# A change to a kernel

A Trainium2 kernel in raw Bass. Each change is traced through the code before it is run; then its result is given, and at the end why.

## The inputs

From the reference program:

~~~python
D_MODEL = 1024
BATCH = 1
SEQ = 512
DEPTH = 2
DEC_BATCH = 8
DEC_SEQ = 4
PAST_LEN = 4096
PAGE_SIZE = 128
N_MIXERS = 2
N_GLA = (DEPTH + 1) // 2
N_HGRN = DEPTH // 2
CHUNK = 64
GLA_HEADS = 4
GLA_KEY_DIM = D_MODEL // 2
GLA_VAL_DIM = D_MODEL
GLA_DK = GLA_KEY_DIM // GLA_HEADS
GLA_DV = GLA_VAL_DIM // GLA_HEADS
GLA_GATE_RANK = 16
GLA_GATE_NORM = 16.0
HGRN_EXPAND = 128
HGRN_HEADS = D_MODEL // HGRN_EXPAND
HGRN_F_DIM = D_MODEL
HGRN_I_DIM = D_MODEL
HGRN_DF = HGRN_F_DIM // HGRN_HEADS
HGRN_DI = HGRN_I_DIM // HGRN_HEADS
D_FF = 2816
PLE_DIM = 256
RMS_EPS = 1e-6
kernel_name = 'hybrid_gla_hgrn2_macaron_step'
_drawn_inputs = setup_inputs
def setup_inputs(seed: int = 0) -> dict:
    key = jax.random.key(seed)
    ks = iter(jax.random.split(key, 40))
    nrm = lambda shape, scale: jax.random.normal(next(ks), shape, jnp.float32) * scale
    gain = lambda shape: 1.0 + nrm(shape, 0.02)
    D = D_MODEL
    gla_in_w = 2 * GLA_KEY_DIM + 2 * GLA_VAL_DIM + GLA_GATE_RANK
    hgrn_in_w = 2 * HGRN_F_DIM + 2 * HGRN_I_DIM
    return {
        'x_prompt': nrm((BATCH, SEQ, D), 1.0),
        'x_sample': nrm((DEC_BATCH, DEC_SEQ, D), 1.0),
        'state_gla': nrm((N_GLA, DEC_BATCH, GLA_HEADS, GLA_DK, GLA_DV), 0.5),
        'state_hgrn': nrm((N_HGRN, DEC_BATCH, HGRN_HEADS, HGRN_DF, HGRN_DI), 0.5),
        'p_prompt': nrm((DEPTH, BATCH, SEQ, PLE_DIM), 1.0),
        'p_sample': nrm((DEPTH, DEC_BATCH, DEC_SEQ, PLE_DIM), 1.0),
        'ffn1_norm': gain((DEPTH, D)),
        'ffn1_w_gu': nrm((DEPTH, D, 2 * D_FF), D ** -0.5),
        'ffn1_w_down': nrm((DEPTH, D_FF, D), D_FF ** -0.5),
        'mix_norm': gain((DEPTH, D)),
        'gla_w_in': nrm((N_GLA, D, gla_in_w), D ** -0.5),
        'gla_w_gk_up': nrm((N_GLA, GLA_GATE_RANK, GLA_KEY_DIM), GLA_GATE_RANK ** -0.5),
        'gla_b_gk': nrm((N_GLA, GLA_KEY_DIM), 0.1),
        'gla_gn': gain((N_GLA, GLA_DV)),
        'gla_w_out': nrm((N_GLA, GLA_VAL_DIM, D), GLA_VAL_DIM ** -0.5),
        'hgrn_w_in': nrm((N_HGRN, D, hgrn_in_w), D ** -0.5),
        'hgrn_gn': gain((N_HGRN, HGRN_DI)),
        'hgrn_w_out': nrm((N_HGRN, HGRN_I_DIM, D), HGRN_I_DIM ** -0.5),
        'hgrn_lower_bounds': nrm((DEPTH, HGRN_F_DIM), 0.1),
        'ffn2_norm': gain((DEPTH, D)),
        'ffn2_w_gu': nrm((DEPTH, D, 2 * D_FF), D ** -0.5),
        'ffn2_w_down': nrm((DEPTH, D_FF, D), D_FF ** -0.5),
        'ple_norm': gain((DEPTH, D)),
        'ple_w_gate': nrm((DEPTH, D, D), D ** -0.5),
        'ple_w_proj': nrm((DEPTH, PLE_DIM, D), PLE_DIM ** -0.5),
        'final_norm': gain((D,)),
    }
def setup_inputs(seed=0):
    import zlib
    import numpy as np
    out = dict(_drawn_inputs(seed))
    spreads = {}
    factors = {'ffn1_norm': 3.729,
     'gla_gn': 15.034,
     'hgrn_gn': 57.296,
     'ffn2_norm': 6.566,
     'ple_norm': 64.0,
     'final_norm': 7.773}
    for name, (base, spread) in spreads.items():
        noise = np.random.default_rng([zlib.crc32(name.encode()), seed]).standard_normal(out[name].shape)
        drawn = base * np.exp(spread * noise) if base else spread * noise
        out[name] = __import__('jax').numpy.asarray(drawn.astype(out[name].dtype))
    for name, factor in factors.items():
        out[name] = (out[name] * factor).astype(out[name].dtype)
    return out
~~~

## The kernel

This version passes the check below. Parts that the changes do not touch are left out, as marked.

~~~python
from contextlib import ExitStack
import concourse.bass as bass
from concourse import mybir
ALU = mybir.AluOpType
ACT = mybir.ActivationFunctionType
F32 = mybir.dt.float32
F32R = mybir.dt.float32r
U32 = mybir.dt.uint32
P = 128
D = 1024
KT_D = D // P
T_PROMPT = 512
N_SEQ, T_SEQ = 8, 4
T_SAMPLE = N_SEQ * T_SEQ
T = T_PROMPT + T_SAMPLE
HALF = T // 2
F_FF = 2816
NF = F_FF // P
# ... lines 19 to 30 left out
NK = NF - PLAIN
# ... lines 32 to 63 left out
class Group:
    def __init__(self, gi):
# ... lines 66 to 84 left out
        self.norm = 1 if self.gla else 5
# ... lines 86 to 109 left out
def _build(nc, a, o, ctx):
    def sb(name, shape, dt=F32, where=ctx):
        return where.enter_context(nc.sbuf_tensor(name, shape, dt))
    ps = ctx.enter_context(nc.psum_tensor("ps", [P, 8, 512], F32))
# ... lines 114 to 121 left out
    ones = sb("ones", [P, P])
# ... lines 123 to 127 left out
    lbd = sb("lbd", [P, 6, KT_D])
    consts = sb("consts", [P, 2])
    rstd = sb("rstd", [P, T])
    rstdT = sb("rstd_tok", [P, 5])
    ssq = sb("ssq", [P, T])
    tG = sb("t_gate", [P, T])
    tU = sb("t_up", [P, T])
    DEC = sb("decay_chunk", [P, 4, NCH])
    DECS = sb("decay_seq", [P, 4, N_SEQ])
    with ExitStack() as region:
        HH = sb("hid_high", [P, NF, T], F32R, region)
        HL = sb("hid_low", [P, NF, T], F32R, region)
    with ExitStack() as region:
        sb("al6_free", [P, NF * T - 4 * 512 - 8 * KH * HALF], F32, region)
        SUM = sb("w_sums", [P, 4, 512], F32, region)
        TD = sb("u_diffs", [P, 4, 2, KH * HALF], F32R, region)
        HID = sb("hidden", [P, NF, T], F32, region)
    with ExitStack() as region:
        sb("al7_free", [P, NF * T - 8 * KH * HALF], F32, region)
        TDF = sb("u_diffs_full", [P, 4, 2, KH * HALF], F32, region)
    with ExitStack() as region:
        XIN = sb("x_tok", [P, 5, D], F32, region)
    with ExitStack() as region:
        YF = sb("y_feat", [P, KT_D, T], F32, region)
        YT = sb("y_tok", [P, 5, D], F32, region)
    with ExitStack() as region:
        PIN = sb("p_tok", [P, 5, PLE], F32, region)
        PH = sb("p_high", [P, 2, T], F32R, region)
        PL = sb("p_low", [P, 2, T], F32R, region)
        PT = sb("p_feat", [P, 2, T], F32, region)
        GT = sb("ple_gate", [P, KT_D, T], F32, region)
        PX = sb("ple_proj", [P, KT_D, T], F32, region)
    with ExitStack() as region:
        OHB = sb("o_high_b", [P, 4, T], F32R, region)
    with ExitStack() as region:
        Q = sb("q", [P, 4 * T], F32, region)
        K = sb("k", [P, 4 * T], F32, region)
        G = sb("gate_sum", [P, 4 * T], F32, region)
        V = sb("v_tok", [P, 5, VCOLS], F32, region)
        AT = sb("attn", [P, 16, P], F32, region)
        ATS = sb("attn_s", [P, 4, T_SAMPLE], F32, region)
# ... lines 169 to 197 left out
    ROWS = rstd[0:VROWS, 0:P]
# ... lines 199 to 204 left out
    names = (
        "raw0 raw1 raw2 raw3 hi_made lo_made mm_units pc masks_made tail_zero const_dma x_in x_in0 x_in1 x_in2 x_in3 w_gkup_in p_in s0_in out_y "
        "out_state dve_const pool_const ident_made x_turned h_done uh_done sq_done u_done ssq_added norm_mm "
        "b11_made diff_u diff_hi diff_lo sums_made sum_hi sum_lo prod_mm part_copied prod_out down_scaled "
        "ln_done rstd_done tg_done up_evicted silu_done hid_mul hid_hi hid_done feat_out v_out lb_a lb_b lb_c "
# ... lines 210 to 219 left out
    def pair(b):
        return ps[:, b:b + 2, 0:HALF]
    def halves(ap):
        return ap.rearrange("p (a b) -> p a b", a=2)
    def tile_of(t3, m):
        if isinstance(m, int):
            return halves(t3[:, m, :])
# ... lines 227 to 234 left out
    LLB, L1M = lbd[:, 3, :], lbd[:, 1, :]
# ... lines 236 to 273 left out
    def p_sample_col(kt):
        return HALF + 32 + kt * T_SAMPLE
    T3, T2, T1, T4 = range(4)
    S3, S1, S2, S4 = range(4)
    P7 = ssq[:, 0:HALF]
    def pair_slots(base, k):
        n = (base + 2 * k) % RING
        return (n, n + 1) if n < RING - 1 else (0, RING - 1)
    def pair_loads(base, F, k, slot):
        n = base + (slot - base) % RING
        return 16 * (n // RING + 1 + (NK // 2) * F + k // 2 + 1)
    def loads(n):
        return 16 * (n // RING + 1 + (NK // 2) * sum(n >= START["ffn", f] + UP_UNITS for f in range(4)))
    def half_slot(w, base, h, n=1):
        return w[:, (base + h // 2) % RING, (h % 2) * 512:(h % 2) * 512 + n * 512]
    def nth(F, per, k, i):
        return per * (NK * F + k) + i
# ... lines 291 to 296 stand in the diff
        def load_unit(base, i, j, src, nkt, width):
            n = base + j
            slot = n % RING
            if n >= RING:
                sp.wait_ge(s["lo_made"], n - RING + 1)
            sp.dma_start(RAW[:, slot, 0:nkt * width].rearrange("p (k n) -> p k n", k=nkt), src)\
              .then_inc(raw_sem[slot], 16)
        def cols(w, k0, k1, c0, n):
            v = w.rearrange("(k p) n -> p k n", p=P)
            return v[:, k0:k1, bass.ds(c0, n)]
        def ffn(F):
            l, base = F // 2, START["ffn", F]
            gu, dn = w_gu[F % 2][l], w_dn[F % 2][l]
            for j in range(UP_UNITS):
                load_unit(base, 0, j, cols(gu, 0, KT_D, (j // 2) * P + (j % 2) * F_FF, P), KT_D, P)
            for k in range(NK):
                g, u = pair_slots(base, k)
# ... lines 314 to 325 left out
        def token_loads():
            sp.dma_start(XIN[0:T_SAMPLE, 4, :], a["x_sample"].rearrange("b t d -> (b t) d")).then_inc(s["x_in"], 16)
            for i in range(XPARTS):
                cols = slice(i * D // XPARTS, (i + 1) * D // XPARTS)
# ... lines 330 to 377 left out
        def ple(l):
            n = START["ple", l]
            for i, m in enumerate(PLE_ORDER):
                if m is None:
# ... lines 382 to 405 left out
    def _(pe):
# ... lines 407 to 411 left out
        def products(slot, nk, k0, kt_total, bank, xh, xl, m0=0, kw=P, before=None, w0=0, cut=HALF, read=None):
            for k in range(nk):
                kk = k0 + k
                if before is not None:
                    before(kk)
                for part, (wk, x) in enumerate((("h", xh), ("h", xl), ("l", xh))):
                    for hf, (t0, t1) in enumerate(((0, cut), (cut, T))):
                        mm = pe.matmul(ps[:, bank + hf, 0:t1 - t0], weights(slot, w0 + k, wk, m0, P, kw),
                                       x[:, kk - w0, t0:t1],
                                       start=(kk == 0 and part == 0), stop=(kk == kt_total - 1 and part == 2))
                if read is not None and k < nk - 1:
                    mm.then_inc(read, 1)
            return mm
        def wait_u(e):
            def before(kk):
                pe.wait_ge(s["u_done"], 8 * e + kk + 1)
            return before
# ... lines 429 to 437 stand in the diff
                    mm = pe.matmul(ps[:, 4, 300 + c:301 + c], ssq[:, t0:t0 + P], ones[:, 0:1], start=True, stop=True)
            mm.then_inc(s["norm_mm"], 1)
        def ffn(F):
            base, e = START["ffn", F], 2 * F
            down = base + UP_UNITS
            def chunk(f):
                bank = 4 * f
                if f == 0 and e == 0:
                    pe.wait_ge(s["h_done"], 5)
                elif f == 0:
# ... lines 448 to 460 stand in the diff
            def diff(t):
                return [lambda k, p=p: TD[:, t, p, k * HALF:(k + 1) * HALF] for p in range(2)]
            def product(h, xh, xl, bank, start):
                for k in range(KH):
                    for part, (w, x) in enumerate(((WH, xh), (WH, xl), (WL, xh))):
                        mm = pe.matmul(ps[:, bank, 0:HALF], half_slot(w, base, h)[:, k * P:(k + 1) * P], x(k),
                                       start=start and k == 0 and part == 0, stop=k == KH - 1 and part == 2,
                                       skip_group_check=True)
                mm.then_inc(s["prod_mm"], 1)
            def last_product(k):
                pe.wait_ge(s["sum_lo"], nth(F, 5, k, 5))
                pe.wait_ge(s["prod_out"], nth(F, 4, k, 2))
                product(5, block_of(UH, 1, 1), block_of(UL, 1, 1), 4 * (k % 2) + 1, False)
            chunk(0)
            chunk(1)
            for k in range(NK):
                b = 4 * (k % 2)
                if k < PLAIN:
                    pe.wait_ge(s["tg_done"], PLAIN * F + k + 1)
                    pe.wait_ge(s["up_evicted"], PLAIN * F + k + 1)
# ... lines 481 to 498 left out
            def down_tile(i, m4, first):
# ... lines 500 to 503 left out
                for u, (k0, k1) in enumerate(DOWN_KT):
                    n = down + 12 * i + m4 * 3 + u
                    unit_ready(n)
                    def before(kk):
                        if first and m4 == 0:
                            pe.wait_ge(s["hid_done"], NF * F + kk + 1)
                            if kk == 4:
                                last_product(NK - 1)
                    products(n % RING, k1 - k0, k0, NF, 2 * m4, HH, HL, before=before).then_inc(s["mm_units"], 1)
# ... lines 513 to 516 left out
        def feature_tile(gr, j, n):
            e = gr.norm
# ... lines 519 to 521 left out
            elif gr.g == 0 and j == 2:
                pe.wait_ge(s["h_done"], 8 * e + 8)
                pe.wait_ge(s["rstd_done"], e + 1)
# ... lines 525 to 546 left out
            products(n % RING, KT_D, 0, KT_D, b, UH, UL,
                     before=wait_u(e) if j == 0 and gr.g == 0 else None,
                     cut=T_PROMPT // 2 if gr.has_r <= j < gr.nfeat else HALF).then_inc(s["mm_units"], 1)
            if j == 0 and gr.g == 0:
                norm(e, True)
# ... lines 552 to 637 left out
        def gk(gr, heads):
            for h in heads:
# ... lines 640 to 642 left out
                for hf, (t0, t1) in enumerate(((0, 2 * P), (2 * P, T))):
                    mm = pe.matmul(ps[:, 2 * h + hf, 0:t1 - t0], WUP[:, h * P:(h + 1) * P], RT[:, t0:t1],
                                   start=True, stop=True)
                mm.then_inc(s["gk_mm"], 1)
        def mix(gr):
# ... lines 648 to 715 left out
            for h in range(NH):
# ... lines 717 to 719 left out
                for t0, t1, dst in ((0, T_PROMPT, ps[:, 4 + h, :]),
                                    (T_PROMPT, T, ps[:, 1, P + h * T_SAMPLE:P + (h + 1) * T_SAMPLE])):
                    for t in range(vt):
                        mm = pe.matmul(dst, ones[:, :], O2[:, h * vt + t, t0:t1], start=(t == 0), stop=(t == vt - 1))
# ... lines 724 to 777 left out
        def ple(l):
            n = START["ple", l]
            e = 4 * l + 3
            for i, m in enumerate(PLE_ORDER):
                unit_ready(n + i)
                if m is not None:
# ... lines 784 to 791 left out
                if m == 0:
                    norm(e)
# ... lines 794 to 801 left out
                if m is None:
                    for j in range(4 * (i - 2), 4 * (i - 2) + 4):
                        if j == 0:
                            pe.wait_ge(s["p_lo"], 2 * l + 2)
                            pe.wait_ge(s["rstd_done"], e + 1)
# ... lines 807 to 853 left out
        for c in range(5):
            cols = P if c < 4 else T_SAMPLE
            tokens = rstd[:, c // 2 * P:c // 2 * P + P] if c % 2 else ssq[:, c * P:c * P + cols]
            mm = pe.matmul(ps[0:cols, 6, c:c + 1], tokens, ones[:, 0:1], start=True, stop=True)
        mm.then_inc(s["norm_mm"], 1)
        for c in range(3, 5):
            if c == 3:
                pe.wait_ge(s["ln_done"], N_LN)
# ... lines 862 to 867 left out
    def _(act):
        def high(n):
            slot = n % RING
            act.wait_ge(raw_sem[slot], loads(n))
            F = sum(n >= START["ffn", f] + UP_UNITS for f in range(4)) - 1
            j = n - START["ffn", max(F, 0)] - UP_UNITS
            if F >= 0 and j < RING:
                act.wait_ge(s["prod_mm"], prod_no(F, NK - 1, ("P2", "P5", "P3", "P4")[j]))
            elif n >= RING:
                act.wait_ge(s["mm_units"], n - RING + 1)
            act.activation(WH[:, slot, :], RAW[:, slot, :], ACT.Copy).then_inc(s["hi_made"], 1)
        def square_out(e, m):
            act.wait_ge(s["h_done"], 8 * e + m + 1)
            act.wait_ge(s["ssq_added"], 8 * e + m - 1)
            act.activation((tG, tU)[m % 2][:, :], H[:, m, :], ACT.Square).then_inc(s["sq_done"], 1)
# ... lines 883 to 887 left out
        def high_out(e, m):
            act.activation(UH[:, m, :], H[:, m, :], ACT.Copy, scale=gain_of(e, m)).then_inc(s["uh_done"], 1)
        def tile_out(e, m, mc):
            act.wait_ge(s["h_done"], m + (8 * e + 1))
            if not isinstance(m, int) or 8 * e + m >= 2:
                act.wait_ge(s["ssq_added"], m + (8 * e - 1))
            if not isinstance(m, int):
                act.wait_ge(s["pool_const"], 1)
            if e < 8:
                act.activation(flat_of(UH, m), flat_of(H, m), ACT.Copy,
                               scale=gain_of(e, m)).then_inc(s["uh_done"], 1)
            act.activation((tG, tU)[mc % 2][:, :], flat_of(H, m), ACT.Square).then_inc(s["sq_done"], 1)
        def gain_of(e, m):
            return gains[:, gain_row(e), m:m + 1] if isinstance(m, int) else \
                gains[:, gain_row(e), bass.ds(m, 1)]
        def norm(e, by_token=False):
            act.preload_act_table_set("natural_log_exp_and_others")
# ... lines 905 to 911 stand in the diff
                act.activation(rstdT[:, :], rstdT[:, :], ACT.Exp, scale=-0.5)
            act.activation(rstd[:, :], rstd[:, :], ACT.Exp, scale=-0.5).then_inc(s["rstd_done"], 1)
        def ffn(F):
            base, e = START["ffn", F], 2 * F
            def wait_raw(k, i):
                slot = pair_slots(base, k)[i]
                act.wait_ge(raw_sem[slot], pair_loads(base, F, k, slot))
                return slot
            def wait_free(k, before, plain):
                if k == 0:
                    act.wait_ge(s["mm_units"], base + plain + 1)
                else:
                    act.wait_ge(s["prod_mm"], prod_no(F, k - 1, before))
            def high_rows(k):
                g = wait_raw(k, 0)
                wait_free(k, "P2", 0)
                act.activation(half_slot(WH, base, 0, 2), RAW[:, g, :], ACT.Copy).then_inc(s["sum_hi"], 1)
# ... lines 929 to 945 left out
            def part_copy(k, i):
# ... lines 947 to 950 left out
                act.activation(ps[:, b + 1, 0:HALF], ps[:, b, 0:HALF], ACT.Copy).then_inc(s["part_copied"], 1)
            def part7(k):
# ... lines 953 to 955 left out
                act.activation(P7, ps[:, 4 * (k % 2) + 3, 0:HALF], ACT.Copy).then_inc(s["part_copied"], 1)
            def up_out(f):
                if f or F:
                    act.wait_ge(s["hid_mul"], NF * F + f)
                act.wait_ge(s["mm_units"], base + 2 * f + 2)
                act.wait_ge(s["pool_const"], 1)
                act.activation(halves(tU[:, :]), pair(4 * f + 2), ACT.Copy, scale=-1.0).then_inc(s["up_evicted"], 1)
            def silu(f):
                if f < PLAIN:
                    act.wait_ge(s["tg_done"], PLAIN * F + f + 1)
                else:
                    act.wait_ge(s["prod_out"], nth(F, 4, f - PLAIN, 4))
                act.activation(tG[:, :], tG[:, :], ACT.Silu).then_inc(s["silu_done"], 1)
            def hid_high(f):
                act.wait_ge(s["hid_mul"], NF * F + f + 1)
                if f >= 2:
                    act.wait_ge(s["sum_lo"], nth(F, 5, NK - 1, 5))
# ... lines 973 to 989 stand in the diff
            for k in range(NK):
                high_corner(k)
                if k == 0:
                    up_out(1)
                    silu(1)
                part_copy(k, 0)
                high_sum4(k)
                if k:
                    silu(k + PLAIN - 1)
                part_copy(k, 1)
                if k + 1 < NK:
                    high_rows(k + 1)
                else:
                    high(base + UP_UNITS)
                    for f in (0, 1):
                        hid_high(f)
# ... lines 1006 to 1011 left out
            high(base + UP_UNITS + 1)
            for f in range(6, 13):
                hid_high(f)
            silu(NF - 1)
            for f in range(13, NF):
                hid_high(f)
                if f == 16:
                    high(base + UP_UNITS + 2)
            for m in range(KT_D):
                for u in range(3):
                    if 3 * m + u:
                        high(base + UP_UNITS + 3 * m + u + 2)
                tile_out(e + 1, m, m)
        def ahead(n):
            if n + 2 < N_UNITS:
                high(n + 2)
        def features(gr):
            n = gr.start
            for j in range(gr.nfeat):
                ahead(n)
                if j == 0 and gr.g == 0:
                    norm(gr.norm, True)
# ... lines 1034 to 1071 left out
        def values_out(gr, tiles):
            act.wait_ge(s["mm_units"], gr.v_unit + 4)
            act.wait_ge(s["rstd_done"], gr.norm + 1)
# ... lines 1075 to 1082 left out
        def level_queries(gr, l):
# ... lines 1084 to 1090 left out
            if l < 2:
                act.activation(sample_compact(EQ, gr, L), sample_blocks(G, gr, L)[1], ACT.Exp, scale=gs)
            for r in range(2):
                ins = act.activation(compact(EQ, gr, L, r), query_half(G, gr, L, r), ACT.Exp, scale=gs)
# ... lines 1095 to 1103 left out
        def level_keys(gr, l):
# ... lines 1105 to 1107 left out
            act.activation(dk, dk, ACT.Exp, scale=gs).then_inc(s["ek_made"], 1)
# ... lines 1109 to 1130 left out
        def gate_end(gr):
# ... lines 1132 to 1136 left out
            act.activation(ex, ex, ACT.Abs).then_inc(s["gd_abs"], 1)
            act.wait_ge(s["gd_abs"], k)
            act.activation(ex, ex, ACT.Exp, scale=-1.0).then_inc(s["gd_exp"], 1)
            act.wait_ge(s["gd_exp"], k)
            act.activation(ex, ex, ACT.Ln, bias=consts[:, 1:2]).then_inc(s["gd_ln"], 1)
            act.wait_ge(s["kx_made"], k)
            act.activation(kk, kk, ACT.Exp).then_inc(s["k_made"], 1)
        def log_sigmoid_tail(gr, x):
# ... lines 1145 to 1147 left out
            act.activation(ex, x, ACT.Abs).then_inc(s["gate_abs"], 1)
            act.wait_ge(s["gate_abs"], k)
            act.activation(ex, ex, ACT.Exp, scale=-1.0).then_inc(s["gate_exp"], 1)
            act.wait_ge(s["gate_exp"], k)
            act.activation(ex, ex, ACT.Ln, bias=consts[:, 1:2]).then_inc(s["gate_ln"], 1)
        def mix(gr):
# ... lines 1154 to 1158 left out
            act.activation(EP[:, 0:NH * T], G[:, 0:NH * T], ACT.Exp, scale=gs).then_inc(s["chunk_exp"], 1)
            act.wait_ge(s["ksuf_made"], 2 * gi + 2)
            act.activation(EX[:, 0:NH * T], EX[:, 0:NH * T], ACT.Exp, scale=gs).then_inc(s["ksuf_exp"], 1)
            act.activation(DEC[:, 0:NH, :].rearrange("p h (a r) -> p (h a) r", r=2), view(G, P - 1, [(2 * P, 2 * NH), (1, 2)]),
                           ACT.Exp, scale=gs).then_inc(s["dec_made"], 1)
            ends = samples(G, gr).rearrange("p (x l) -> p x l", l=T_SEQ)[:, :, T_SEQ - 1]
            act.activation(DECS[:, 0:NH, :].rearrange("p h b -> p (h b)"), ends, ACT.Exp, scale=gs).then_inc(s["dec_made"], 1)
# ... lines 1166 to 1193 left out
            act.activation(ORS[:, 0:NH, 0:T_PROMPT], ps[:, 4:4 + NH, :], ACT.Ln, bias=consts[:, 0:1], scale=1.0 / gr.V)\
               .then_inc(s["var_ln"], 1)
            act.activation(ORS[:, 0:NH, T_PROMPT:T], ps[:, 1, P:P + NH * T_SAMPLE].rearrange("p (h t) -> p h t", h=NH),
                           ACT.Ln, bias=consts[:, 0:1], scale=1.0 / gr.V).then_inc(s["var_ln"], 1)
            act.wait_ge(s["var_ln"], 2 * gi + 2)
            for h in range(NH):
                act.activation(ORS[:, h, :], ORS[:, h, :], ACT.Exp, scale=-0.5).then_inc(s["ors_made"], 1)
# ... lines 1201 to 1212 left out
        def ple(l):
# ... lines 1214 to 1218 left out
            for i, m in enumerate(PLE_ORDER):
# ... lines 1220 to 1222 left out
                if m == 0:
                    norm(e)
# ... lines 1225 to 1227 left out
                if m is None:
# ... lines 1229 to 1263 left out
            act.wait_ge(s["h_done"], m)
            act.activation(H[:, m, :], psf[:, 1024 * (m % 4):1024 * (m % 4) + T], ACT.Copy).then_inc(s["h_done"], 1)
        def square(c):
            rows = P if c < 4 else T_SAMPLE
            x = XIN[0:rows, c, :]
            act.activation(x, x, ACT.Square, accum_out=rstdT[0:rows, c:c + 1]).then_inc(s["sq_done"], 4 if c == 4 else 1)
        def square_sums(c):
            rows = P if c < 4 else T_SAMPLE
            turn = mirror if c % 2 else ident
            act.activation(tG[0:rows, c * P:c * P + rows], turn[0:rows, 0:rows], ACT.Copy, scale=rstdT[0:rows, c:c + 1])\
               .then_inc(s["ssq_added"], 4 if c == 4 else 1)
        for m in range(KT_D):
            if m % 2:
                x_out(m)
            if m == 0:
                act.wait_ge(s["vec_made"], 1)
            act.wait_ge(s["h_done"], m + 1)
# ... lines 1281 to 1300 stand in the diff
            out_proj(l)
            ffn(2 * l + 1)
            ple(l)
        act.preload_act_table_set("natural_log_exp_and_others")
        act.wait_ge(s["norm_mm"], 9)
        act.activation(rstdT[:, 0:4], ps[:, 6, 0:4], ACT.Ln, bias=consts[:, 0:1], scale=1.0 / D).then_inc(s["ln_done"], 1)
        act.activation(rstdT[0:T_SAMPLE, 4:5], ps[0:T_SAMPLE, 6, 4:5], ACT.Ln, bias=consts[0:T_SAMPLE, 0:1], scale=1.0 / D)\
           .then_inc(s["ln_done"], 1)
        act.wait_ge(s["ln_done"], N_LN)
        act.activation(rstdT[:, 0:4], rstdT[:, 0:4], ACT.Exp, scale=-0.5).then_inc(s["rstd_done"], 1)
        act.activation(rstdT[0:T_SAMPLE, 4:5], rstdT[0:T_SAMPLE, 4:5], ACT.Exp, scale=-0.5).then_inc(s["rstd_done"], 1)
        act.wait_ge(s["rstd_done"], 10)
        for c in (1, 3):
            act.wait_ge(s["y_turned"], c + 1)
            act.activation(YT[:, c, :], psf[:, 1024 * c:1024 * c + D], ACT.Copy, scale=rstdT[:, c:c + 1]).then_inc(s["y_out_a"], 1)
    @block.vector
    def _(dve):
        def low(n):
            slot = n % RING
            dve.wait_ge(s["hi_made"], n + 1)
            dve.tensor_tensor(WL[:, slot, :], RAW[:, slot, :], WH[:, slot, :].bitcast(F32), ALU.subtract)\
               .then_inc(s["lo_made"], 1)
        def ahead(n):
            if n + 2 < N_UNITS:
                low(n + 2)
        def tile_low(e, m):
            if e == 8:
                return
            dve.wait_ge(s["uh_done"], m + (8 * e + 1))
            sc = gains[:, gain_row(e), m:m + 1] if isinstance(m, int) else gains[:, gain_row(e), bass.ds(m, 1)]
            dve.scalar_tensor_tensor(out=flat_of(UL, m), in0=flat_of(H, m), scalar=sc,
                                     in1=flat_of(UH, m).bitcast(F32), op0=ALU.mult, op1=ALU.subtract)\
               .then_inc(s["u_done"], 1)
        def ffn(F):
            base, e = START["ffn", F], 2 * F
            t1, t2 = slice(0, HALF), slice(HALF, T)
            def gate_out(f):
                if f or F:
                    dve.wait_ge(s["hid_mul"], NF * F + f)
# ... lines 1340 to 1346 stand in the diff
                    dve.wait_ge(s["b11_made"], 4 * F + i + 1)
                    dve.scalar_tensor_tensor(out=td(T1, i), in0=H[:, i, t2], scalar=gains[:, gain_row(e), i:i + 1],
                                             in1=SUM[:, i, 0:HALF], op0=ALU.mult, op1=ALU.subtract).then_inc(s["diff_u"], 1)
                for i in range(KH):
# ... lines 1351 to 1356 stand in the diff
                for i in range(KH):
                    dve.scalar_tensor_tensor(out=td(T4, i), in0=H[:, KH + i, t1], scalar=gains[:, gain_row(e), KH + i:KH + i + 1],
                                             in1=td(T2, i), op0=ALU.mult, op1=ALU.subtract).then_inc(s["diff_u"], 1)
            def diffs_low():
                dve.wait_ge(s["diff_u"], 16 * F + 16)
                for i, (t, sign) in enumerate(((T1, -1.0), (T2, -1.0), (T3, 1.0), (T4, -1.0))):
                    dve.wait_ge(s["diff_hi"], 4 * F + i + 1)
                    dve.scalar_tensor_tensor(out=TD[:, t, 1, :], in0=TDF[:, t, 1, :], scalar=sign,
                                             in1=TD[:, t, 0, :].bitcast(F32), op0=ALU.mult, op1=ALU.subtract)\
                       .then_inc(s["diff_lo"], 1)
            def sums(k):
                g, u = pair_slots(base, k)
                for slot in (g, u):
                    dve.wait_ge(raw_sem[slot], pair_loads(base, F, k, slot))
                if k:
                    dve.wait_ge(s["sum_lo"], nth(F, 5, k - 1, 3))
                else:
                    dve.wait_ge(s["diff_u"], 16 * F + 12)
                corners = bass.AP(RAW[:, 0, 0:1].tensor, RAW[:, g, 0:1].offset,
                                  [list(RAW[:, 0, 0:1].ap[0]), [(u - g) * UNIT + 512, 2], [1, 512]])
                dve.tensor_tensor(SUM[:, S3:S1 + 1, :], corners,
                                  RAW[:, u, 0:512].rearrange("p (o n) -> p o n", o=1).to_broadcast([P, 2, 512]), ALU.add)\
                   .then_inc(s["sums_made"], 1)
            def sum2(k):
                g, u = pair_slots(base, k)
                dve.wait_ge(s["sums_made"], nth(F, 3, k, 1))
                if k:
                    dve.wait_ge(s["sum_lo"], nth(F, 5, k - 1, 2))
                dve.tensor_tensor(SUM[:, S2, :], SUM[:, S1, :], RAW[:, g, 0:512], ALU.add).then_inc(s["sums_made"], 1)
# ... lines 1386 to 1391 left out
            def low_part(k, i):
                g, u = pair_slots(base, k)
                h, n, src = ((0, 2, RAW[:, g, :]), (4, 1, SUM[:, S2, :]),
                             (2, 2, SUM[:, S3:S1 + 1, :].rearrange("p i n -> p (i n)")),
                             (6, 1, RAW[:, u, 512:1024]), (5, 1, SUM[:, S4, :]))[i]
                dve.wait_ge(s["sum_hi"], nth(F, 5, k, i + 1))
                dve.tensor_tensor(half_slot(WL, base, h, n), src, half_slot(WH, base, h, n).bitcast(F32), ALU.subtract)\
                   .then_inc(s["sum_lo"], 1)
            def out11(k):
                dve.wait_ge(s["hid_mul"], NF * F + PLAIN + k)
                dve.wait_ge(s["prod_mm"], prod_no(F, k, "P2"))
                dve.tensor_tensor(tG[:, t1], ps[:, 4 * (k % 2), 0:HALF], rstd[:, t1], ALU.mult).then_inc(s["prod_out"], 1)
            def out22(k):
                b = 4 * (k % 2)
                dve.wait_ge(s["prod_mm"], prod_no(F, k, "P5"))
                dve.wait_ge(s["part_copied"], nth(F, 3, k, 3))
                dve.tensor_tensor(tU[:, t2], ps[:, b + 1, 0:HALF], P7, ALU.add).then_inc(s["prod_out"], 1)
            def out21(k):
                b = 4 * (k % 2)
                dve.wait_ge(s["prod_mm"], prod_no(F, k, "P4"))
                dve.tensor_tensor(tU[:, t1], ps[:, b + 2, 0:HALF], P7, ALU.add).then_inc(s["prod_out"], 1)
            def out12(k):
                dve.wait_ge(s["prod_mm"], prod_no(F, k, "P3"))
                dve.tensor_tensor(tG[:, t2], ps[:, 4 * (k % 2) + 1, 0:HALF], rstd[:, t2], ALU.mult).then_inc(s["prod_out"], 1)
            def last_hidden():
                dve.wait_ge(s["prod_out"], nth(F, 4, NK - 1, 4))
                dve.wait_ge(s["silu_done"], NF * (F + 1))
                dve.wait_ge(s["hid_mul"], NF * (F + 1) - 1)
                dve.tensor_tensor(HID[:, NF - 1, :], tG[:, :], tU[:, :], ALU.mult).then_inc(s["hid_mul"], 1)
# ... lines 1421 to 1434 stand in the diff
                if k:
                    out21(k - 1)
                low_part(k, 2)
                low_part(k, 3)
                sum4(k)
                if k:
                    out12(k - 1)
                low_part(k, 4)
                if k + 1 < NK:
                    sums(k + 1)
                    sum2(k + 1)
                    low_part(k + 1, 0)
                else:
                    low(base + UP_UNITS)
                out11(k)
                if k + 1 < NK:
                    low_part(k + 1, 1)
# ... lines 1452 to 1458 left out
            low(base + UP_UNITS + 1)
# ... lines 1460 to 1462 left out
            for f in range(10, NF):
# ... lines 1464 to 1466 left out
                if f == 16:
                    low(base + UP_UNITS + 2)
            for m in range(KT_D):
                for u in range(3):
                    if 3 * m + u:
                        low(base + UP_UNITS + 3 * m + u + 2)
                dve.wait_ge(s["mm_units"], base + UP_UNITS + 3 * m + 3)
                b = 2 * (m % 4)
                dve.scalar_tensor_tensor(out=pair(b), in0=pair(b), scalar=-0.5, in1=halves(rstd[:, :]),
                                         op0=ALU.mult, op1=ALU.mult).then_inc(s["down_scaled"], 1)
                dve.wait_ge(s["down_scaled"], KT_D * F + m + 1)
                dve.tensor_tensor(tile_of(H, m), pair(b), tile_of(H, m), ALU.add).then_inc(s["h_done"], 1)
                tile_low(e + 1, m)
        def feature_out(gr, j, n, dst, scale=None):
            dve.wait_ge(s["mm_units"], n + 1)
            dve.wait_ge(s["rstd_done"], gr.norm + 1)
            src = pair(gr.feat_bank(j))
            if scale is None:
                dve.tensor_tensor(halves(dst), src, halves(rstd[:, :]), ALU.mult).then_inc(s["feat_out"], 1)
            else:
                dve.scalar_tensor_tensor(out=halves(dst), in0=src, scalar=scale, in1=halves(rstd[:, :]),
                                         op0=ALU.mult, op1=ALU.mult).then_inc(s["feat_out"], 1)
        def head_out(gr, j, n, t, h, scale):
            dve.wait_ge(s["mm_units"], n + 1)
            dve.wait_ge(s["rstd_done"], gr.norm + 1)
            b = gr.feat_bank(j)
            for dst, src, r in ((prompt_of(t, h).rearrange("p (a n) -> p a n", a=2), ps[:, b:b + 2, 0:2 * P], halves(rstd[:, 0:T_PROMPT])),
                                (sample_of(t, gr, h), ps[:, b + 1, 2 * P:2 * P + T_SAMPLE], rstd[:, T_PROMPT:T])):
                if scale is None:
# ... lines 1496 to 1499 left out
        def gates_out(gr, heads):
            for h in heads:
# ... lines 1502 to 1504 left out
                dve.tensor_scalar(halves(main), ps[:, 2 * h:2 * h + 2, 0:2 * P], bgk[:, h:h + 1], None, ALU.add)
                dve.tensor_scalar(rest, ps[:, 2 * h + 1, 2 * P:2 * P + T_SAMPLE], bgk[:, h:h + 1], None, ALU.add)\
                   .then_inc(s["x_out"], 1)
        def features(gr):
# ... lines 1509 to 1512 left out
            if gr.gi == 1:
                dve.wait_ge(s["x_out"], 4)
                dve.tensor_copy(halves(G[:, 0:2 * T_PROMPT]), OG[:, 6:8, 0:T_PROMPT])
                dve.tensor_copy(halves(samples(G, gr)), OG[:, 6:8, T_PROMPT:T]).then_inc(s["x_made"], 1)
                dve.wait_ge(s["x_made"], 1)
            for j, (dst, h, scale) in enumerate(dests):
# ... lines 1519 to 1535 left out
                if h is None:
# ... lines 1537 to 1763 left out
        def out_proj(l):
# ... lines 1765 to 1768 left out
            for m in range(KT_D):
# ... lines 1770 to 1773 left out
                dve.tensor_tensor(tile_of(H, m), pair(OUT_BANKS[m]), tile_of(H, m), ALU.add).then_inc(s["h_done"], 1)
# ... lines 1775 to 1777 left out
        def ple(l):
# ... lines 1779 to 1783 left out
                dve.tensor_tensor(H[:, m, :], H[:, m, :], GT[:, m, :], ALU.add).then_inc(s["h_done"], 1)
            for i, m in enumerate(PLE_ORDER):
# ... lines 1786 to 1794 left out
                if m is not None:
# ... lines 1796 to 1805 left out
                    dve.wait_ge(s["rstd_done"], e + 1)
                    dve.tensor_tensor(halves(GT[:, m, :]), pair(2 * (m % 4)), halves(rstd[:, :]), ALU.mult).then_inc(s["ple_t"], 1)
# ... lines 1808 to 1812 left out
                for j in range(4 * (i - 2), 4 * (i - 2) + 4):
# ... lines 1814 to 1817 left out
                    dve.tensor_copy(halves(PX[:, j, :]), pair(2 * ((j + 2) % 4))).then_inc(s["p_out"], 1)
# ... lines 1819 to 1826 left out
        dve.memset(ones[:, :], 1.0).then_inc(s["dve_const"], 1)
# ... lines 1828 to 1831 left out
            dve.tensor_copy(H[:, m, :], psf[:, 1024 * (m % 4):1024 * (m % 4) + T]).then_inc(s["h_done"], 1)
# ... lines 1833 to 1835 left out
        for m in range(KT_D):
# ... lines 1837 to 1840 left out
            if m in (1, 6):
                low(m // 6)
        dve.wait_ge(s["vec_made"], 1)
        dve.tensor_tensor(lbd[:, 0, :], lbr[:, 0, :], lbr[:, 1, :], ALU.subtract).then_inc(s["lb_a"], 1)
# ... lines 1845 to 1848 left out
        dve.wait_ge(s["lb_a"], 1)
        dve.tensor_scalar(lbd[:, 4, :], lbd[:, 0, :], -1.0, None, ALU.mult).then_inc(s["lb_a"], 1)
        def bounds():
            dve.wait_ge(s["lb_a"], 2)
            dve.wait_ge(s["lb_c"], 1)
            dve.scalar_tensor_tensor(out=LLB, in0=lbd[:, 4, :], scalar=0.0, in1=lbd[:, 5, :], op0=ALU.min, op1=ALU.subtract)\
               .then_inc(s["lb_done"], 1)
            dve.scalar_tensor_tensor(out=L1M, in0=lbd[:, 0, :], scalar=0.0, in1=lbd[:, 5, :], op0=ALU.min, op1=ALU.subtract)\
# ... lines 1857 to 1869 left out
        dve.tensor_copy(rstd[:, 0:2 * P].rearrange("p (a t) -> p a t", a=2), odd_chunks(ssq[:, :], -1)).then_inc(s["ssq_turned"], 1)
        dve.wait_ge(s["rstd_done"], 10)
        for c in (0, 2, 4):
            rows = P if c < 4 else T_SAMPLE
            dve.wait_ge(s["y_turned"], c + 1)
            dve.tensor_scalar(YT[0:rows, c, :], psf[0:rows, 1024 * (c % 4):1024 * (c % 4) + D], rstdT[0:rows, c:c + 1],
                              None, ALU.mult).then_inc(s["y_out_v"], 1)
    @block.gpsimd
    def _(pool):
        def square_in(e, m, mc, first):
            pool.wait_ge(s["sq_done"], m + (8 * e + 1))
# ... lines 1881 to 1888 left out
        def ffn(F):
            for f in range(NF - 1):
                if f < PLAIN:
                    pool.wait_ge(s["up_evicted"], PLAIN * F + f + 1)
                else:
                    pool.wait_ge(s["prod_out"], nth(F, 4, f - PLAIN, 4))
                pool.wait_ge(s["silu_done"], NF * F + f + 1)
                pool.tensor_tensor(HID[:, f, :], tG[:, :], tU[:, :], ALU.mult).then_inc(s["hid_mul"], 1)
            squares(2 * F + 1)
        def mix(gr):
            gi, NH = gr.gi, gr.NH
            if gr.g == 0:
                pool.wait_ge(s["h_done"], 8 * gr.norm + 8)
# ... lines 1902 to 1905 left out
            if gr.g == 0:
                pool.wait_ge(s["ssq_added"], 8 * gr.norm + 8)
# ... lines 1908 to 1936 left out
        pool.memset(tG[:, 4 * P:T], 0.0).then_inc(s["tail_zero"], 1)
        pool.memset(consts[:, 0:1], EPS).then_inc(s["pc"], 1)
        pool.memset(consts[:, 1:2], 1.0).then_inc(s["pool_const"], 1)
# ... lines 1940 to 1977 left out
_OUTS = [("y_p", (1, T_PROMPT, D)), ("y_s", (N_SEQ, T_SEQ, D)), ("gla_p", (1, 1, 4, 128, 256)),
# ... lines 1979 to 1995 left out
~~~

## The check

Each version is built for the chip and then run in the instruction-level simulator with its race detector on. The run must end, and the outputs must be finite and agree with the reference within bounds. A version can fail by a data race, a semaphore race, a deadlock, NaN or inf, wrong values, a read of memory that it has not written, or a refusal by the build. The simulator fills memory that was never written with NaN and refuses most reads of bytes that still belong to an earlier tile. The race detector takes semaphore waits and drains, with what follows from them, as order. Queue order serves between TensorE's matmuls and transposes, except in the row-tile case below; on another engine it does not order a compute instruction's write after an earlier compute instruction's read, whatever the distance. It also counts as data races, when nothing orders them, two engines on one PSUM bank and 32-partition quadrant, reads included; two matmuls from different row tiles of one tiling mode into one bank and quadrant; and two Pool instructions in which different Q7 cores both read or both write the same 16 partitions, the cores being counted from each operand's start partition. A wait on an engine's compute instruction covers its earlier compute instructions. Most reads of SBUF or PSUM bytes last written under another tensor's name are refused, padding included.

## Change 1, to the kernel above

~~~diff
--- before.py
+++ after.py
@@ -291,6 +291,8 @@
     def prod_no(F, k, i):
         n = 7 * k + {"P1": 0, "P6": 2, "P2": 3, "P7": 4, "P5": 5, "P4": 6, "P3": 8}[i]
         return 7 * NK * F + min(max(n, 1), 7 * NK)
+    def norm_bank(e):
+        return 4 if e else 2
     block = ctx.enter_context(nc.Block())
     @block.sync
     def _(sp):
@@ -429,9 +431,11 @@
         def norm(e, by_token=False):
             pe.wait_ge(s["ssq_added"], 8 * e + 8)
             pe.wait_ge(s["h_done"], 8 * e + 7)
+            if e == 0:
+                pe.wait_ge(s["up_evicted"], 1)
             sums = ssq if e else tG
             for hf in range(2):
-                mm = pe.matmul(ps[:, 4 + hf, 0:HALF], ones[:, :], sums[:, hf * HALF:(hf + 1) * HALF], start=True, stop=True)
+                mm = pe.matmul(ps[:, norm_bank(e) + hf, 0:HALF], ones[:, :], sums[:, hf * HALF:(hf + 1) * HALF], start=True, stop=True)
             if by_token:
                 for c in range(5):
                     t0 = c * P if c < 4 else LASTTILE
@@ -448,13 +452,14 @@
                     pe.wait_ge(s["h_done"], 8 * e + 6)
                 else:
                     pe.wait_ge(s["h_done"], 8 * e + 8)
-                    pe.wait_ge(s["rstd_done"], e + 1)
+                    if e:
+                        pe.wait_ge(s["rstd_done"], e + 1)
                 for up in range(2):
                     n = base + 2 * f + up
                     unit_ready(n)
                     products(n % RING, KT_D, 0, KT_D, bank + 2 * up, UH, UL,
                              before=wait_u(e) if f == 0 else None).then_inc(s["mm_units"], 1)
-                    if f == 0 and up == 0:
+                    if up == 0 and f == (0 if e else 1):
                         norm(e)
             def block_of(x, kh, th):
                 return lambda k: x[:, kh * KH + k, th * HALF:(th + 1) * HALF]
@@ -905,7 +910,7 @@
             act.wait_ge(s["norm_mm"], e + 1)
             if by_token:
                 act.activation(rstdT[:, :], ps[:, 4, 300:305], ACT.Ln, bias=consts[:, 0:1], scale=1.0 / D).then_inc(s["ln_done"], 1)
-            act.activation(halves(rstd[:, :]), pair(4), ACT.Ln, bias=consts[:, 0:1], scale=1.0 / D).then_inc(s["ln_done"], 1)
+            act.activation(halves(rstd[:, :]), pair(norm_bank(e)), ACT.Ln, bias=consts[:, 0:1], scale=1.0 / D).then_inc(s["ln_done"], 1)
             done = e + 1 + (e > 0) + (e > 4)
             act.wait_ge(s["ln_done"], done)
             if by_token:
@@ -973,17 +978,32 @@
                 if f >= 6:
                     act.wait_ge(s["prod_mm"], prod_no(F, NK - 1, ("P7", "P6", "P5", "P4")[(f - 6) // 4]))
                 act.activation(HH[:, f, :], HID[:, f, :], ACT.Copy).then_inc(s["hid_hi"], 1)
-            high(base + 2)
-            high(base + 3)
+            if e:
+                high(base + 2)
+                high(base + 3)
+            else:
+                square(0)
+                square(1)
+                act.wait_ge(s["sq_done"], 2)
             for i in range(KH):
                 act.wait_ge(s["h_done"], 8 * e + i + 1)
                 act.activation(SUM[:, i, 0:HALF], H[:, i, 0:HALF], ACT.Copy, scale=gain_of(e, i)).then_inc(s["b11_made"], 1)
-            norm(e)
+            if e:
+                norm(e)
+            else:
+                high(base + 2)
+                high(base + 3)
+                token_sums()
+                up_out(0)
             for i, (t, sign) in enumerate(((T1, -1.0), (T2, -1.0), (T3, 1.0), (T4, -1.0))):
                 act.wait_ge(s["diff_u"], 16 * F + 4 * i + 4)
                 act.activation(TD[:, t, 0, :], TDF[:, t, 1, :], ACT.Copy, scale=sign).then_inc(s["diff_hi"], 1)
-            high_rows(0)
-            up_out(0)
+            if e:
+                high_rows(0)
+                up_out(0)
+            else:
+                norm(e)
+                high_rows(0)
             silu(0)
             high_sum2(0)
             high_sums(0)
@@ -1281,20 +1301,24 @@
             high_out(0, m)
             if m in (1, 6):
                 high(m // 6)
-        for c in range(5):
-            square(c)
-        act.wait_ge(s["tail_zero"], 1)
-        act.wait_ge(s["sq_done"], 8)
-        for c in range(5):
-            square_sums(c)
-        act.wait_ge(s["lb_a"], 1)
-        act.activation(lbd[:, 1, :], lbd[:, 0, :], ACT.Abs).then_inc(s["lb_b"], 1)
-        act.wait_ge(s["lb_b"], 1)
-        act.activation(lbd[:, 2, :], lbd[:, 1, :], ACT.Exp, scale=-1.0).then_inc(s["lb_b"], 1)
-        act.wait_ge(s["lb_b"], 2)
-        act.activation(lbd[:, 5, :], lbd[:, 2, :], ACT.Ln, bias=consts[:, 1:2]).then_inc(s["lb_c"], 1)
+        def token_sums():
+            for c in range(2, 5):
+                square(c)
+            act.wait_ge(s["tail_zero"], 1)
+            act.wait_ge(s["sq_done"], 8)
+            for c in range(5):
+                square_sums(c)
+        def lower_bounds():
+            act.wait_ge(s["lb_a"], 1)
+            act.activation(lbd[:, 1, :], lbd[:, 0, :], ACT.Abs).then_inc(s["lb_b"], 1)
+            act.wait_ge(s["lb_b"], 1)
+            act.activation(lbd[:, 2, :], lbd[:, 1, :], ACT.Exp, scale=-1.0).then_inc(s["lb_b"], 1)
+            act.wait_ge(s["lb_b"], 2)
+            act.activation(lbd[:, 5, :], lbd[:, 2, :], ACT.Ln, bias=consts[:, 1:2]).then_inc(s["lb_c"], 1)
         for l in range(2):
             ffn(2 * l)
+            if l == 0:
+                lower_bounds()
             for g in range(2):
                 features(GROUPS[2 * l + g])
                 mix(GROUPS[2 * l + g])
@@ -1340,7 +1364,7 @@
                 dve.wait_ge(s["mm_units"], base + 2 * f + 2)
                 dve.wait_ge(s["rstd_done"], e + 1)
                 dve.tensor_tensor(halves(tG[:, :]), pair(4 * f), halves(rstd[:, :]), ALU.mult).then_inc(s["tg_done"], 1)
-            def diffs():
+            def diffs(unit=None):
                 def td(t, i):
                     return TDF[:, t, 1, i * HALF:(i + 1) * HALF]
                 for i in range(KH):
@@ -1351,6 +1375,8 @@
                     dve.wait_ge(s["diff_u"], 16 * F + i + 1)
                     dve.scalar_tensor_tensor(out=td(T2, i), in0=H[:, KH + i, t2], scalar=gains[:, gain_row(e), KH + i:KH + i + 1],
                                              in1=td(T1, i), op0=ALU.mult, op1=ALU.subtract).then_inc(s["diff_u"], 1)
+                if unit is not None:
+                    low(unit)
                 for i in range(KH):
                     dve.wait_ge(s["diff_u"], 16 * F + 4 + i + 1)
                     dve.tensor_tensor(td(T3, i), td(T2, i), SUM[:, i, 0:HALF], ALU.subtract).then_inc(s["diff_u"], 1)
@@ -1421,14 +1447,25 @@
             def hid_low(f):
                 dve.wait_ge(s["hid_hi"], NF * F + f + 1)
                 dve.tensor_tensor(HL[:, f, :], HID[:, f, :], HH[:, f, :].bitcast(F32), ALU.subtract).then_inc(s["hid_done"], 1)
-            low(base + 2)
-            low(base + 3)
-            diffs()
-            gate_out(0)
-            diffs_low()
-            sums(0)
-            sum2(0)
-            low_part(0, 0)
+            if e:
+                low(base + 2)
+                low(base + 3)
+                diffs()
+            else:
+                diffs(base + 2)
+                low(base + 3)
+            if e:
+                gate_out(0)
+                diffs_low()
+                sums(0)
+                sum2(0)
+                low_part(0, 0)
+            else:
+                sums(0)
+                sum2(0)
+                diffs_low()
+                gate_out(0)
+                low_part(0, 0)
             low_part(0, 1)
             gate_out(1)
             for k in range(NK):
~~~

### Trace

1. The hunks, in order.
- `norm_bank(e)` is new: 2 for e = 0, otherwise 4.
- PE `norm` for e = 0 waits `up_evicted` 1 and writes banks 2 and 3 instead of 4 and 5.
- PE `chunk` drops the `rstd_done` wait of f = 1 for e = 0, and issues `norm` after the gate unit of f = 1.
- ACT `norm` reads `pair(norm_bank(e))`.
- ACT `ffn` for F = 0 becomes: `square(0)`, `square(1)`, wait `sq_done` 2, four `SUM` copies, `high` 2 and 3, `token_sums()`, `up_out(0)`, the `TD` highs, `norm`, `high_rows(0)`.
- The ACT prologue turns into `token_sums` (squares 2 to 4 and the sums) and `lower_bounds`, which is called after `ffn(0)`.
- DVE `diffs(unit)` places `low(base + 2)` before the T3 loop. For e = 0, `sums`, `sum2` and `diffs_low` come before `gate_out(0)`.

2. Bank arithmetic of the moved norm. For f = 0, the gate is in banks 0 and 1 and up in 2 and 3; for f = 1 the gate is in 4 and 5 and up in 6 and 7. The norm is issued after f = 1's gate, so 4 and 5 hold live sums and 2 and 3 are used. Are 2 and 3 still being read by ACT? `up_out(0)` reads `pair(2)` and increments `up_evicted`, and PE holds at `pe.wait_ge(s["up_evicted"], 1)`. ACT reads the norm in banks 2 and 3 and then signals `ln_done` and `rstd_done`. DVE `gate_out(0)` waits `rstd_done` 1, and PE's first k trip waits `tg_done` 1 before reusing banks 0 to 3. That chain is complete.

3. Does the new order deadlock? PE needs units 2 and 3 low. DVE `low(base + 2)` comes after four T1 and four T2 operations, which need `b11_made` 1 to 4 and their own `diff_u`. ACT makes these before `high(base + 2)`, and that high has the raw load to wait for. `up_out(0)` needs `mm_units` base + 2, that is units 0 and 1, lowered in the prologue. `token_sums` needs `sq_done` 8: 1 + 1 from squares 0 and 1, 1 + 1 + 4 from 2, 3 and 4. `ssq_added` then reaches 4 + 4 = 8, which PE's norm needs. ACT's `norm(0)` waits only after the four `diff_hi` copies, whose `diff_u` values 4, 8, 12 and 16 need no rstd. DVE runs `sums(0)`, `sum2(0)` and `diffs_low` before it waits for `rstd_done`. No cycle appears.

4. `lower_bounds` after `ffn(0)`: `bounds()` waits `lb_c` 1, and its call is in a part left out. ACT's `lb_a` 1 comes from the DVE prologue. Nothing printed has DVE need `lb_c` before the end of `ffn(0)`; the place of the call cannot be settled here.

5. The moved squares read and write `XIN` in place: `act.activation(x, x, ACT.Square, ...)`. Formerly all five finished, with `sq_done` 8 awaited, before ffn began. Now `SUM` is written between them. Do the two names share bytes? Each `with ExitStack() as region` frees its tensors at the end, so every region starts where the others do.

6. Offsets per partition, from that common start. NF = 22 and T = 544, so NF*T = 11968. KH = 4 (a half slot is 512 = 4 * 128 and `KH + i` runs to 7), and HALF = 272. `al6_free` is 11968 - 2048 - 8704 = 1216 floats = 4864 bytes. `SUM` therefore covers [4864, 13056), row i from 4864 + 2048i, and the copies write 1088 bytes of each row:
- i = 0: [4864, 5952)
- i = 1: [6912, 8000)
- i = 2: [8960, 10048)
- i = 3: [11008, 12096)

`XIN` chunk c is [4096c, 4096c + 4096): c = 1 is [4096, 8192), c = 2 is [8192, 12288). Rows 0 and 1 fall into chunk 1, which `square(1)` and `sq_done` 2 have retired. Rows 2 and 3 fall into chunk 2, whose square is yet to come.

7. Could another line of the layout separate them? An allocator that grew downwards would put `XIN` at [-20480, 0) and `SUM` at [-13056, -4864), chunk 2 at [-12288, -8192): they still overlap. No printed line moves either name.

8. So follow ACT. `act.activation(SUM[:, 2, 0:HALF], H...)` and row 3 write into chunk 2; `high(base + 2)` and `high(base + 3)` follow; then `square(2)` reads `XIN[:, 2, :]`, 128 partitions, and writes its square back over the same bytes. No wait on `b11_made` stands before it on ACT.

9. The DVE side of the same bytes. T1 for i = 2 and 3 reads `SUM[:, i, 0:HALF]` after `b11_made` 3 and 4, and T3 reads them again after `low(base + 2)`. `square(2)` waits for neither `diff_u` 4 nor 12: `high(base + 2)` waits for `raw_sem` only, plus `mm_units` if past the ring. ACT's write by `square(2)` and DVE's reads of `SUM` are unordered. For T3 the `hi_made` wait inside `low` covers ACT only up to the high, which precedes the square. This is a data race on every schedule.

10. T3 writes too. TDF starts at 13056 (3264 floats of `al7_free`); `td(T3, i)` is t = 0, half 1: [17408, 21760). `XIN` chunk 4 is [16384, 20480), used by `square(4)` on partitions 0 to 31. DVE's T3 is held by `hi_made` base + 3 and `diff_u` only, both available before `square(4)`. That is a second unordered pair. T1 ([34816, 39168)) and T2 ([26112, 30464)) lie beyond `XIN`.

11. Consequences on values: token chunk 2's sum of squares would take in copies of scaled H in 544 of its 1024 columns, and T3's subtrahend would be squares. `square(2)` also reads bytes last written under the name `w_sums`, which the check refuses too. The refusal and the race meet at the same instruction.

12. The remaining places. `tG` is written by `square_sums`, read by PE's norm, and rewritten by `gate_out(0)` only after `rstd_done`: closed. `sums(0)` overwrites `SUM` after `diff_u` 12, past the last T3 read: closed. `up_out(0)` writes `tU` before `silu(0)` and Pool's product, and Pool waits `up_evicted`: closed.

13. Weighing. The control flow and banks hold, but the memory does not: only chunks 0 and 1 are squared before `SUM` rows 2 and 3 and T3 overwrite chunks 2 and 4. Several pairs between ACT and DVE have no order on any schedule. The forecast is a data race, first at `square(2)` against `SUM` rows 2 and 3; the rival is the refusal of that same read for bytes of another name, then wrong values.

Verdict before the run: it fails with a data race (chance of passing: 4 in 100).

### Result

The version failed with a data race.

~~~text
RaceCondition: Single-core race (core 0)
READ(x_tok) without proper synchronization with prior op WRITE(w_sums) which is Activation instruction #28, but this READ is only synchronized with Activation instructions through #25.
Prior Instruction I-19196 : ACT Activation wait:S[h_done]>=3 out=[dt.float32@w_sums_set+1024:[[2048, 128], [1, 272]]] in=[dt.float32@h_resid_set+1088:[[4352, 128], [1, 272]], 0, dt.float32@vectors_set+2:[[95, 128], [1, 1]], 0] func=ActivationFunctionType.Copy  update:S[b11_made]++1
Current Instruction I-19203 : ACT Activation out=[dt.float32@x_tok_set+2048:[[5120, 128], [1, 1024]], dt.float32@rstd_tok_set+2:[[5, 128], [1, 1]]] in=[dt.float32@x_tok_set+2048:[[5120, 128], [1, 1024]], 0, 1, 0] func=ActivationFunctionType.Square  update:S[sq_done]++1
~~~

## Trying a fix

Steps 6 and 8 found this fault: instruction #28, I-19196, is the `SUM` row 2 copy (`w_sums` offset 1024), and I-19203 is `square(2)` (`x_tok` offset 2048). ACT is synchronized only through #25. All five squares must finish before any `SUM` copy, which also closes step 10's pair.

~~~diff
--- before.py
+++ after.py
@@ -983,7 +983,7 @@
                 high(base + 3)
             else:
-                square(0)
-                square(1)
-                act.wait_ge(s["sq_done"], 2)
+                for c in range(5):
+                    square(c)
+                act.wait_ge(s["sq_done"], 8)
             for i in range(KH):
                 act.wait_ge(s["h_done"], 8 * e + i + 1)
@@ -1303,6 +1303,4 @@
                 high(m // 6)
         def token_sums():
-            for c in range(2, 5):
-                square(c)
             act.wait_ge(s["tail_zero"], 1)
             act.wait_ge(s["sq_done"], 8)
~~~

The five squares reach `sq_done` 8 before the first `SUM` copy, so `b11_made` also carries their end to DVE before T3 is written. The sums, the moved norm and `lower_bounds` keep their new places, and `ssq_added` still reaches 8. Two left-out places remain a risk: where `bounds()` is called, which could deadlock, and where `mirror` lies, which `square_sums` now reads later. Both are likely harmless, so a pass is expected. Chance of passing: 83 in 100.

The patched version passed the check.

The passing run (not a chip run) shows the reported race and step 10's pair gone. The patch gives up the later place of squares 2 to 4 and keeps the moved sums and norm. "All five squares must finish before any `SUM` copy" is too strong: the copies touch only chunks 1 and 2, and T3 only chunk 4. The forecast's `bounds()` and `mirror` rested on left-out lines; neither caused a failure. The `sq_done` wait left in `token_sums` is redundant.

## Why change 1 failed

By the check, semaphore waits and drains give the order. In the failing version no wait or drain on ACT that covers the `SUM` row 2 copy stands before `square(2)`, which reads bytes that the copy wrote. Before the change, ACT finished all five squares and waited `sq_done` 8 before `ffn`.

A chip would be harmed (not run): even in issue order the copies destroy x values not yet squared, and `square(2)` can overwrite `SUM` before DVE's T3 reads it.

The trace in hindsight. The forecast was right, and steps 6 and 8 decided it. The message reports a write and a read both on ACT; steps 9 and 13 gave more weight to the ACT and DVE pairs, which are real but were not reported. Step 12 is false in one place: "`sums(0)` overwrites `SUM` after `diff_u` 12 ... closed". That settles T3 only. `sums(0)` writes `SUM` row 1, 6912 to 8960, which reaches into chunk 2, and nothing printed orders it with `square(2)` in the failing version. In the patched version `sq_done` 8 stands before the copies, and `b11_made` carries it to DVE, which closes this pair and step 10's. Step 4 left the place of `bounds()` open; the patched version keeps `lower_bounds` after `ffn(0)` and passed, so that place brings no deadlock.

To carry over. When reads of a buffer are moved later in a kernel whose regions reuse one address range, compute the byte ranges of every tensor that any engine can now write before those reads end, and check each against the part of the buffer still to be read. Where the moved instructions also write the buffer in place, check those writes against the reads of the tensors that share its bytes.
